# A change to a kernel

A Trainium2 kernel in raw Bass. Each change is traced through the code before it is run; then its result is given, and at the end why.

## The inputs

From the reference program:

~~~python
D_MODEL = 1024
BATCH = 1
SEQ = 256
DEPTH = 2
N_MIXERS = 2
CONV_WIDTH = 3
MLA_HEADS = 8
Q_LORA = 384
KV_LORA = 256
QK_NOPE = 128
QK_ROPE = 64
QK_HEAD = QK_NOPE + QK_ROPE
V_HEAD = 128
ROPE_THETA = 10000.0
ATTN_BLOCK = 128
PEER_HEADS = 8
PEER_KEYS = 128
PEER_EXPERTS = PEER_KEYS * PEER_KEYS
PEER_DKEY = 256
PEER_HALF = PEER_DKEY // 2
PEER_TOPK = 16
PEER_CHUNK = 128
NORM_EPS = 1e-6
kernel_name = "hybrid_shortconv_mla_peer_adaln"
_drawn_inputs = setup_inputs
def setup_inputs(seed: int = 0) -> dict:
    key = jax.random.key(seed)
    ks = jax.random.split(key, 24)
    f32 = jnp.float32
    n_conv = (DEPTH + N_MIXERS - 1) // N_MIXERS
    n_mla = DEPTH // N_MIXERS
    D = D_MODEL
    def nrm(k, shape, std):
        return jax.random.normal(k, shape, f32) * std
    def gain(k, shape):
        return 1.0 + 0.02 * jax.random.normal(k, shape, f32)
    x = jax.random.normal(ks[0], (BATCH, SEQ, D), f32)
    c = jax.random.normal(ks[1], (BATCH, D), f32)
    positions = jnp.broadcast_to(jnp.arange(SEQ, dtype=jnp.int32)[None, :], (BATCH, SEQ))
    return {
        "x": x,
        "c": c,
        "positions": positions,
        "tok_norm": gain(ks[2], (DEPTH, D)),
        "ch_norm": gain(ks[3], (DEPTH, D)),
        "ada_w": nrm(ks[4], (DEPTH, D, 6 * D), 0.5 * D ** -0.5),
        "ada_b": nrm(ks[5], (DEPTH, 6 * D), 0.02),
        "conv_in_w": nrm(ks[6], (n_conv, D, 3 * D), D ** -0.5),
        "conv_w": nrm(ks[7], (n_conv, CONV_WIDTH, D), CONV_WIDTH ** -0.5),
        "conv_out_w": nrm(ks[8], (n_conv, D, D), D ** -0.5),
        "mla_in_w": nrm(ks[9], (n_mla, D, Q_LORA + KV_LORA + QK_ROPE), D ** -0.5),
        "q_a_norm": gain(ks[10], (n_mla, Q_LORA)),
        "kv_a_norm": gain(ks[11], (n_mla, KV_LORA)),
        "q_b_w": nrm(ks[12], (n_mla, Q_LORA, MLA_HEADS * QK_HEAD), Q_LORA ** -0.5),
        "kv_b_w": nrm(ks[13], (n_mla, KV_LORA, MLA_HEADS * (QK_NOPE + V_HEAD)), KV_LORA ** -0.5),
        "q_norm": gain(ks[14], (n_mla, QK_HEAD)),
        "k_norm": gain(ks[15], (n_mla, QK_HEAD)),
        "mla_out_w": nrm(ks[16], (n_mla, MLA_HEADS * V_HEAD, D), (MLA_HEADS * V_HEAD) ** -0.5),
        "peer_q_w": nrm(ks[17], (DEPTH, D, PEER_HEADS * PEER_DKEY), D ** -0.5),
        "peer_subkeys": nrm(ks[18], (DEPTH, PEER_HEADS, 2, PEER_KEYS, PEER_HALF), PEER_HALF ** -0.5),
        "peer_u": nrm(ks[19], (DEPTH, PEER_EXPERTS, D), D ** -0.5),
        "peer_v": nrm(ks[20], (DEPTH, PEER_EXPERTS, D), 0.5),
    }
def setup_inputs(seed=0):
    import zlib
    import numpy as np
    out = dict(_drawn_inputs(seed))
    spreads = {}
    factors = {'tok_norm': 3.017,
     'ch_norm': 19.67,
     'q_a_norm': 8.0,
     'kv_a_norm': 8.0,
     'q_norm': 8.0,
     'k_norm': 8.0}
    for name, (base, spread) in spreads.items():
        noise = np.random.default_rng([zlib.crc32(name.encode()), seed]).standard_normal(out[name].shape)
        drawn = base * np.exp(spread * noise) if base else spread * noise
        out[name] = __import__('jax').numpy.asarray(drawn.astype(out[name].dtype))
    for name, factor in factors.items():
        out[name] = (out[name] * factor).astype(out[name].dtype)
    return out
~~~

## The kernel

This version passes the check below. Parts that the changes do not touch are left out, as marked.

~~~python
from contextlib import ExitStack
import numpy as np
import concourse.bass as bass
from concourse import mybir
F32 = mybir.dt.float32
F32R = mybir.dt.float32r
BF16 = mybir.dt.bfloat16
F16 = mybir.dt.float16
U32 = mybir.dt.uint32
I32 = mybir.dt.int32
ALU = mybir.AluOpType
ACT = mybir.ActivationFunctionType
AX = mybir.AxisListType
P = 128
D = 1024
KB = D // P
T = 256
TT = T // P
HEADS = 8
Q_LORA, KV_LORA, ROPE, NOPE, VH = 384, 256, 64, 128, 128
HALF_ROPE = ROPE // 2
QB, KVB = Q_LORA // P, KV_LORA // P
KEYS, TOPK = 128, 16
PAIRS = 2 * HEADS
SEL = HEADS * TOPK
EPS = 1e-6
QK_HEAD = NOPE + ROPE
RAW = 4
HI, LO = 4, 2
HI_LEAD = HI - 1
ADA = 6
ADA_FIRST = 40
QUART = KEYS // 4
AHEAD = QUART
GT = 16
DUP = 4
AFTER = (1, 2, 3, 5, 6, 7)
SEARCH = [p for h in range(HEADS) for p in [("q", 2 * h), ("q", 2 * h + 1)] + ([("u", AFTER.index(h))] if h in AFTER else [])]
EARLY = len(AFTER)
# ... lines 40 to 46 stand in the diff
    return range((j - SCATTER) * FIRST // n, (j - SCATTER + 1) * FIRST // n)
QUAD = 4
CANDS = 64
CAND_ROWS = ((0, 0, 1, 16), (16, 1, 3, 8), (40, 4, 4, 4), (56, 8, 8, 1))
G_SCALE = 2.0 ** 14
NEG = -3.0e38
C_ID, C_ONE, C_MASK = 0, 128, 256
C_HEAD = 640
C_GROUP = C_HEAD + 15
C_FIRST = C_GROUP + 12
C_SPREAD = C_FIRST + 8
C_FREQ = C_SPREAD + 2 * P
C_N = C_FREQ + 1
V_TOK, V_CH, V_ADAB, V_CONV, V_QA, V_KVA, V_QN, V_KN = 0, 16, 32, 128, 152, 155, 157, 160
V_N = 164
STAGES = [("conv_in", 24), ("conv_out", 8), ("sel0", 22), ("ahead0", 26), ("mix0", 192), ("last0", 32),
          ("mla_in", 7), ("v_b", 2), ("k_b", 4), ("q_b", 6), ("mla_out", 8),
          ("sel1", 22), ("ahead1", 26), ("mix1", 192), ("last1", 32)]
DENSE, _d = {}, 0
for _name, _count in [("conv_in", 24), ("conv_out", 8), ("peer_q0", 16), ("mla_in", 7), ("q_b", 6), ("k_b", 4),
                      ("v_b", 2), ("mla_out", 8), ("peer_q1", 16)]:
    DENSE[_name] = _d
    _d += _count
BASE, _n = {}, 0
for _name, _count in STAGES:
    BASE[_name] = _n
    _n += _count
WIDTHS = {BASE["q_b"] + _j: 2 * Q_LORA for _j in range(6)} | {BASE["k_b"] + _j: 2 * KV_LORA for _j in range(4)}
MLA_ORDER = (3, 4, 5, 6, 0, 1, 2)
PAIRS_IN_ORDER = ("conv_in", "conv_out", "sel0", "mla_in", "mla_out", "sel1")
QB_ORDER = (4, 5, 0, 1, 2, 3)
TWO_PI = 2.0 * np.pi
sq_before = {1: 0, 3: TT}
PI_1 = 6.28125
PI_2 = float(np.float32(np.floor((TWO_PI - PI_1) * 2.0 ** 21) / 2.0 ** 21))
PI_3 = float(np.float32(TWO_PI - PI_1 - PI_2))
ROUND = 12582912.0
def program(nc, xT_in, c_in, pos_in, vec_in, con_in, ada_in, pan_in, key_in, iota_in, u_in, v_in, out):
    ctx = ExitStack()
    with ctx:
# ... lines 87 to 108 left out
        ia_t = sb("ia_t", [P, T * DUP], BF16)
        ib_t = sb("ib_t", [P, T * DUP], BF16)
        g32_t = sb("g32_t", [P, T])
        gh_t = sb("gh_t", [P, T * DUP], F16)
        gl_t = sb("gl_t", [P, T * DUP], F16)
        hot_b = sb("hot_b", [P, 2, KEYS * GT], BF16)
        hot_a = sb("hot_a", [P, 2, QUART * GT], BF16)
        hot_g = sb("hot_g", [P, 2, 2 * QUART * GT], F16)
# ... lines 117 to 129 left out
        most, rest = (lambda a: two(a)[:, :, 0:T - GT]), (lambda a: two(a)[:, :, T - GT:T])
# ... lines 131 to 171 left out
        iota_w = arena[:, 5120:5120 + KEYS * GT // 2].bitcast(BF16)
        eq = [arena[:, a:a + SEL * TOPK].bitcast(BF16) for a in (13312, 3584)]
        g_high, g_low = [arena[:, a:a + T // 2].bitcast(F16) for a in (6144, 6144 + T // 2)]
# ... lines 175 to 248 left out
        idx_copied = sem("chosen_experts_repeated")
# ... lines 250 to 252 left out
        gate_parts = sem("gate_parts_ready")
        gates_spread = sem("gate_parts_repeated")
        gate_copied = sem("turned_gates_copied")
# ... lines 256 to 258 left out
        g_read = sem("gates_copied")
# ... lines 260 to 311 left out
        def _(sp):
# ... lines 313 to 384 left out
            for t in range(TT):
                for g in range(2):
                    sp.wait_ge(yt_added, 4 + 2 * t + g + 1)
                    part = lambda a: a.rearrange("p (k t) -> p k t", t=T)[:, 4 * g:4 * g + 4, t * P:(t + 1) * P]
                    sp.dma_start(part(out), part(xT[:])).then_inc(s_out, 16)
            sp.wait_ge(s_out, 64)
        @block.tensor
        def _(pe):
            def product(bank, slots, col0, kb, act0, acts=norm_act):
                for k in range(kb):
                    w = slice(col0 + k * P, col0 + (k + 1) * P)
# ... lines 396 to 403 left out
            def pair_hi(hi, count, slots, acts, k0, k1, wait=None):
                for p in range(2):
# ... lines 406 to 408 left out
                    for k in range(k0, k1):
                        if p == 0:
                            pe.wait_ge(hi, count + k + 1)
                        w = slice(k * P, (k + 1) * P)
# ... lines 413 to 416 left out
            def pair_lo(lo, count, slots, acts):
                for p, s in enumerate(slots):
                    for k in range(KB):
                        if p == 0:
                            pe.wait_ge(lo, count + k + 1)
                        w = slice(k * P, (k + 1) * P)
# ... lines 423 to 484 left out
            def spread_rstd(n):
                pe.wait_ge(rstd_ready, n)
                for t in range(TT):
                    mm = pe.matmul(STAT[:, T + t * P:T + (t + 1) * P], rstd[:, t:t + 1].broadcast_to([P, P]), ident,
                                   start=True, stop=True)
                mm.then_inc(rstd_spread, 1)
            def busy(bank, count):
                for _ in range(count):
                    pe.matmul(bank[:], zero[:], zero[:].unsqueeze(1).broadcast_to([P, 4, P]), start=True, stop=True)
# ... lines 494 to 503 left out
            def wide_u_panel(l, stage, j, unroll, it, nth, bank):
# ... lines 505 to 507 left out
                for k in range(KB):
                    w, a = slice(k * P, (k + 1) * P), slice(k * T, (k + 1) * T)
# ... lines 510 to 514 left out
            def v_products(slots, par, e, t, halves=range(2)):
                a = slice(e * T + t * P, e * T + (t + 1) * P)
# ... lines 517 to 527 left out
            def scatter_side(l, par, count):
                pe.wait_ge(hot_ready, count)
                pe.wait_ge(g_read, count + 1)
                hb = hot_b[:, par, :].rearrange("p (t b) -> p t b", t=GT)
                hg = hot_g[:, par, :].rearrange("p (t a) -> p t a", t=GT)
                for t in range(GT):
                    o = t % (GT // 2) * 2 * QUART
                    mm = pe.matmul(GB[t // (GT // 2)][:, o:o + 2 * QUART], hb[:, t, :], hg[:, t, :], start=True,
                                   stop=True)
                mm.then_inc(g_done, 1)
            def scatter(l, par, count):
                pe.wait_ge(hot_ready, count)
                pe.wait_ge(g_read, count)
                hb = hot_b[:, par, :].rearrange("p (t b) -> p t b", t=GT)
                hg = hot_g[:, par, :].rearrange("p (t x a) -> p t x a", x=2, t=GT)
                for t in range(GT):
                    for x in range(2):
                        mm = pe.matmul(GB[par][:, t * QUART:(t + 1) * QUART], hb[:, t, :], hg[:, t, x, :],
                                       start=(x == 0), stop=(x == 1))
                mm.then_inc(g_done, 1)
            def peer(l):
                busy(SC[0], 4)
                block_square_sum(2 * l + 2)
                busy(SC[0], 2)
                spread_rstd(2 * l + 2)
                busy(SC[0], 4)
                pe.wait_ge(s_key, 16 * (l + 1))
                def scores(i, h, p):
                    pe.wait_ge(pan_read[l], i + 3)
                    pe.wait_ge(sc_used, 16 * l + 2 * h + p + 1)
                    for t in range(TT):
                        mm = pe.matmul(SC[p][:, t * P:(t + 1) * P], q_sb[:, p, t * P:(t + 1) * P],
                                       keys[:, (2 * h + p) * KEYS:(2 * h + p + 1) * KEYS], start=True, stop=True)
                    mm.then_inc(sc_done, 1)
                for i, (kind, n) in enumerate(SEARCH):
                    if i == 0:
                        first_pair(norm_hi, norm_ready, KB * (2 * l + 1), lambda p: wait_u(l, f"sel{l}", p, 0, 0, p + 1))
                    if i > 1:
                        u_panel(l, f"sel{l}", i, 0, 0, i + 1, PAN[i % 2])
                    if i and SEARCH[i - 1][0] == "q":
                        scores(i - 1, *divmod(SEARCH[i - 1][1], 2))
                def turn(t):
                    pe.wait_ge(dec_done, TT * l + t + 1)
                    for x in range(2):
                        chosen = eq[t].rearrange("p (n j) -> p n j", j=TOPK)[:, x * SEL:(x + 1) * SEL]
                        for j in range(TOPK):
                            pe.matmul(GB[t][:, x * P:(x + 1) * P], chosen[:, :, j], ident_b[:],
                                      start=(j == 0), stop=(j == TOPK - 1))
                    mm = pe.transpose(GB[t][:, 2 * P:3 * P], gate[:, t, :], ident)
                    mm.then_inc(idx_done, 1)
                for j in range(AHEAD - EARLY):
                    if j in TURN:
                        turn(TURN.index(j))
                    u_panel(l, f"ahead{l}", j, 0, 0, len(SEARCH) + 1 + j, PAN[j % 2])
                    for g in groups_after(j) if j >= SCATTER else ():
                        scatter(l, g % 2, 64 * l + g + 1)
                for n in range(4):
                    pe.matmul(YB[n][:], zero[:], act_hi[:, 0:512], start=True, stop=False, skip_group_check=True)
                for q in range(3):
                    with pe.Fori(0, 8) as it:
                        for s in range(2):
                            j = 64 * q + 4 * s
                            wide_u_panel(l, f"mix{l}", j, 8, it, it * 4 + (96 * l + 32 * q + 2 * s + 1), PAN[0])
                            pe.wait_ge(wt_ready, it * 2 + (64 * l + 16 * q + s + 1))
                            v_panel(f"mix{l}", j + 1, 8, it, s, 0)
                            wide_u_panel(l, f"mix{l}", j + 2, 8, it, it * 4 + (96 * l + 32 * q + 2 * s + 2), PAN[1])
                            scatter_side(l, s, it * 2 + (64 * l + 16 * (q + 1) + s + 1))
                            v_panel(f"mix{l}", j + 3, 8, it, s, 1)
                with pe.Fori(0, 7) as it:
                    for s in range(2):
                        pe.wait_ge(wt_ready, it * 2 + (64 * l + 48 + s + 1))
                        v_panel(f"last{l}", 2 * s, 4, it, s, 0)
                        v_panel(f"last{l}", 2 * s + 1, 4, it, s, 1)
                pe.wait_ge(wt_ready, 64 * l + 48 + 14 + 1)
                for e in range(2):
                    v_panel(f"last{l}", e, 4, 7, 0, e)
                def turn_y(t):
                    for g in range(2):
                        pe.wait_ge(y_copied[g], TT * l + t + 1)
                        if t:
                            pe.wait_ge(yt_added, 4 * l + g + 1)
                        for k in range(4):
                            o = t * D + (4 * g + k) * P
                            mm = pe.transpose(GB[g][:, k * P:(k + 1) * P], yrow[:, o:o + P], ident)
                        mm.then_inc(yt_done, 1)
                pe.wait_ge(wt_ready, 64 * l + 48 + 14 + 2)
                slots = []
                for e in range(2):
                    slots.append(wait_split(f"last{l}", 2 + e, 4, 7))
                    mm = v_products(slots[e], 1, e, 0)
                mm.then_inc(y_done, 1)
                for e in range(2):
                    mm = v_products(slots[e], 1, e, 1, (0,))
                mm.then_inc(y_done, 1)
                turn_y(0)
# ... lines 623 to 634 left out
            def spread_latent_rstd(n):
                pe.wait_ge(lat_rstd, n)
                for t in range(TT):
                    mm = pe.matmul(STAT[:, T + t * P:T + (t + 1) * P], rstd[:, 2 * n + t:2 * n + t + 1].broadcast_to([P, P]),
                                   ident, start=True, stop=True)
                mm.then_inc(lat_spread, 1)
            def attention():
# ... lines 642 to 663 left out
                for k in range(KVB):
                    pe.wait_ge(lo_done, ring("v_b", k)[3] + RAW)
                    for n, bank in enumerate(VB):
                        a = slice(n // 2 * P, n // 2 * P + P)
                        w = slice(n % 2 * 512, n % 2 * 512 + 512)
# ... lines 669 to 699 left out
                def spread_key_rstd(n):
                    bank = BC[n]
                    for e in range(2):
                        for t in range(TT):
                            if n == 0:
                                w = rk_rope[:, (2 * t + e) * P:(2 * t + e + 1) * P]
                            else:
                                c = 8 + 8 * t + 2 * (n - 1) + e
                                w = rstd[:, c:c + 1].broadcast_to([P, P])
# ... lines 709 to 799 left out
        def _(act):
            def split_hi(stage, j, unroll=0, it=0):
# ... lines 802 to 805 left out
                nc.scalar.copy(w_hi[:, slot, 0:width], raw[:, slot, 0:width]).then_inc(hi_done, 1)
            def split_act(n, c0, width):
                act.wait_ge(f32_ready, n)
                nc.scalar.copy(act_hi[:, c0:c0 + width], lat[:, c0:c0 + width]).then_inc(act_hi_ready, 1)
            def warm(func):
                nc.scalar.activation(warm_to[:], eps[:], func)
            def squares(t, half=None):
                by_block = lambda a, w: a.rearrange("p (k t) -> p k t", t=w)
                k = slice(0, KB) if half is None else slice(half * KB // 2, (half + 1) * KB // 2)
# ... lines 815 to 826 left out
            def conv_high(k):
# ... lines 828 to 830 left out
                nc.scalar.copy(conv_act[0][k], conv_ps[k]).then_inc(conv_hi, 1)
            def residual_panels(stage, after):
                warm(ACT.Sqrt)
                for i in range(KB):
                    split_hi(*((stage, i + HI_LEAD) if i + HI_LEAD < KB else (after, i + HI_LEAD - KB)))
                    act.wait_ge(evac[stage], i + 3)
                    c = slice(i * T, (i + 1) * T)
# ... lines 838 to 841 left out
            def copy_low(l, stage, j, unroll, it, bank, slot):
                act.wait_ge(pan_done, ring(stage, j, unroll, it)[3] + HI)
                nc.scalar.copy(ring_g[:, bass.ds(slot * T, T)], bank[:, T:2 * T]).then_inc(lo_copied, 1)
            def gelu_sum(slot):
                g = ring_g[:, bass.ds(slot * T, T)]
                nc.scalar.activation(g, g, ACT.Gelu).then_inc(u_gelu, 1)
            def copy_gates(quarter, par, count, token0):
                act.wait_ge(g_done, count + 2)
                g = arena[:, quarter % 2 * QUART * T:(quarter % 2 + 1) * QUART * T].rearrange("p (a t) -> p a t", t=T)
                nc.scalar.copy(g[:, :, bass.ds(token0, GT)], GB[par][:].rearrange("p (t a) -> p a t", a=QUART)
                               ).then_inc(g_read, 1)
            def copy_first(quarter, count, token0):
                act.wait_ge(g_done, count + 2)
                g = arena[:, quarter % 2 * QUART * T:(quarter % 2 + 1) * QUART * T].rearrange("p (a t) -> p a t", t=T)
                for n in range(2):
                    i = nc.scalar.copy(g[:, :, bass.ds(token0 + n * (GT // 2), GT // 2)],
                                       GB[n][:].rearrange("p (t x a) -> p x a t", x=2, a=QUART)[:, 0])
                i.then_inc(g_first, 1)
            def split_weighted(par, count):
                act.wait_ge(w_mul, count)
                nc.scalar.copy(wt_hi[:, par, :], w32[:]).then_inc(wt_hi_ready, 1)
            def peer(l):
                rms_of(2 * l + 2)
                act.sem_inc(pan_read[l], 2)
                normalise(2 * l + 2, l, 3)
                warm(ACT.Gelu)
                for i, (kind, n) in enumerate(SEARCH):
                    split_hi(f"sel{l}", i + HI_LEAD)
                    if kind == "q":
                        act.wait_ge(pan_done, ring(f"sel{l}", i)[3] + HI)
                        nc.scalar.copy(q_sb[:, n % 2, :], PAN[i % 2][:, 0:T]).then_inc(pan_read[l], 1)
                    else:
                        gelu(l, f"sel{l}", i, 0, 0, PAN[i % 2], n)
                def turned(t):
                    act.wait_ge(idx_done, TT * l + t + 1)
                    nc.scalar.mul(g32_t[:, t * P:(t + 1) * P], GB[t][:, 2 * P:3 * P], G_SCALE
                                  ).then_inc(gate_copied, 1)
                    for n, to in enumerate((ia_t, ib_t)):
# ... lines 880 to 891 stand in the diff
                    split_hi(f"ahead{l}", j + HI_LEAD)
                    gelu(l, f"ahead{l}", j, 0, 0, PAN[j % 2], EARLY + j)
                    if j == EXP_AFTER:
                        act.wait_ge(gate_in, l + 1)
                        nc.scalar.copy(keyx, top_i.rearrange("p t n -> p (t n)")).then_inc(keys_cast, 1)
                        nc.scalar.activation(gate, gate, ACT.Exp).then_inc(gate_exp, 1)
                        warm(ACT.Gelu)
                    if j == EXP_AFTER + 3:
                        act.wait_ge(ranks_ready, l + 1)
                        for x, f in enumerate((row_f, col_f)):
                            i = nc.scalar.copy(rank_places(1, x), f[:, SEL:2 * SEL].unsqueeze(2).broadcast_to([P, SEL, QUAD]))
                        i.then_inc(ranks_cast, 1)
                    for g in groups_after(j) if j >= SCATTER else ():
                        copy_gates(0, g % 2, 64 * l + g + 1, g * GT)
                split_weighted(0, 64 * l + 1)
                def split_part(part, ready, count, done):
                    act.wait_ge(ready, count)
                    nc.scalar.copy(part(wt_hi[:, 0, :]), part(w32[:])).then_inc(done, 1)
                def mix_body(q, it, end):
                        for s in range(2):
                            j = 64 * q + 4 * s
                            split_hi(f"mix{l}", j + HI_LEAD, 8, it)
                            copy_low(l, f"mix{l}", j, 8, it, PAN[0], it * 4 + 2 * s)
                            split_hi(f"mix{l}", j + 1 + HI_LEAD, 8, it)
                            act.wait_ge(u_summed, it * 4 + (96 * l + 32 * q + 2 * s + 3))
                            split_hi(f"mix{l}", j + 2 + HI_LEAD, 8, it)
                            gelu_sum(it * 4 + 2 * s)
                            if end and s:
                                split_part(most, w_most, 3 * l + q + 1, wt_hi_most)
                            copy_low(l, f"mix{l}", j + 2, 8, it, PAN[1], it * 4 + (2 * s + 1))
                            copy_first(q + 1, it * 2 + (64 * l + 16 * (q + 1) + s + 1), (it * 2 + s) * GT)
                            if end and s:
                                split_part(rest, w_mul, it * 2 + (64 * l + 16 * q + s + 2), wt_hi_ready)
                            else:
                                split_weighted(1 - s, it * 2 + (64 * l + 16 * q + s + 2))
                            act.wait_ge(u_summed, it * 4 + (96 * l + 32 * q + 2 * s + 4))
                            split_hi(f"mix{l}", j + 3 + HI_LEAD, 8, it)
# ... lines 929 to 966 left out
            nc.scalar.copy(rstd[:, T:2 * T], STAT[:, T:2 * T]).then_inc(rstd0_copied, 1)
# ... lines 968 to 970 left out
            for k in range(KB):
                act.wait_ge(by_rstd, 1 + k * 2 // KB)
                c = slice(k * T, (k + 1) * T)
# ... lines 974 to 992 left out
            def latent_squares(n, k0, blocks):
                act.wait_ge(lat_in, n)
                c = slice(k0 * T, (k0 + blocks) * T)
                nc.scalar.activation(sqn[:, c], lat[:, c], ACT.Square).then_inc(lat_sq, 1)
            def copy_keys(j):
                act.wait_ge(pan_done, ring("k_b", j)[3] + HI)
                c = slice(j * 2 * T, (j + 1) * 2 * T)
                nc.scalar.copy(kn[:, c], PAN[j % 2][:]).then_inc(evac["k_b"], 1)
# ... lines 1001 to 1014 left out
            for k in range(KVB):
                act.wait_ge(f32_ready, k + 1)
                nc.scalar.copy(kv_act[0][k], SC[k][:, 0:T]).then_inc(act_hi_ready, 1)
# ... lines 1018 to 1030 left out
            for k, count in ((0, 2), (2, 2), (1, 3)):
                act.wait_ge(f32_ready, KVB + count)
                nc.scalar.copy(norm_act[0][k], q_lat[k]).then_inc(act_hi_ready, 1)
# ... lines 1034 to 1045 left out
            def nope_squares(p):
                act.wait_ge(evac["q_b"], p + 1)
                c = slice(p * 2 * T, (p + 1) * 2 * T)
# ... lines 1049 to 1070 left out
            for i in range(HEADS + 3):
                if 2 <= i <= HEADS + 1:
                    act.wait_ge(p_tr, i - 1)
                    nc.scalar.copy(pT[:, i % 2, :], TR[i % 2][:, 0:384]).then_inc(p_copied, 1)
# ... lines 1075 to 1081 left out
                if i >= 3:
                    h = i - 3
                    act.wait_ge(o_done, h + 1)
                    nc.scalar.copy(act_hi[:, h * T:(h + 1) * T], (OV, STAT)[h % 2][:, 0:T]).then_inc(o_hi, 1)
# ... lines 1086 to 1088 left out
        def _(pool):
            def split_lo(stage, j, unroll=0, it=0):
# ... lines 1091 to 1097 left out
                pool.tensor_tensor(w_lo[:, lo_slot, 0:width], raw[:, slot, 0:width],
                                   w_hi[:, slot, 0:width].bitcast(F32), ALU.subtract).then_inc(lo_done, 1)
# ... lines 1100 to 1106 left out
            for half in range(2):
                c = slice(half * KB * T // 2, (half + 1) * KB * T // 2)
                by_block = lambda a: a.rearrange("p (k t) -> p k t", t=T)
                pool.tensor_tensor(by_block(act32[:, c]), by_block(xT[:, c]),
                                   rstd[:, T:2 * T].unsqueeze(1).broadcast_to([P, KB // 2, T]), ALU.mult).then_inc(by_rstd, 1)
# ... lines 1112 to 1131 left out
        def _(dve):
            def split_lo(stage, j, unroll=0, it=0):
# ... lines 1134 to 1137 left out
                dve.tensor_tensor(w_lo[:, lo_slot, 0:width], raw[:, slot, 0:width], w_hi[:, slot, 0:width].bitcast(F32),
                                  ALU.subtract).then_inc(lo_done, 1)
# ... lines 1140 to 1165 left out
            def scale_x(n):
                dve.wait_ge(rstd_spread, n)
                for k in range(KB):
                    c = slice(k * T, (k + 1) * T)
                    dve.scalar_tensor_tensor(out=act32[:, c], in0=xT[:, c], scalar=gain[:, k:k + 1], in1=STAT[:, T:2 * T],
                                             op0=ALU.mult, op1=ALU.mult).then_inc(scaled, 1)
            def normalised_lo(n, l, s0):
                sh = mod_col(l, s0)
                for k in range(KB):
                    dve.wait_ge(norm_hi, KB * (n - 1) + k + 1)
                    c = slice(k * T, (k + 1) * T)
                    dve.scalar_tensor_tensor(out=act_lo[:, c], in0=act32[:, c], scalar=mod[:, sh + k:sh + k + 1],
                                             in1=act_hi[:, c].bitcast(F32), op0=ALU.add, op1=ALU.subtract
                                             ).then_inc(norm_ready, 1)
            def add_to_x(stage, l, last_count, between=None):
                for j in range(KB):
                    wait_product(stage, j)
                    xk = xT[:, j * T:(j + 1) * T]
                    dve.scalar_tensor_tensor(out=xk, in0=PAN[j % 2][:, 0:T], scalar=mod[:, mod_col(l, 2) + j:mod_col(l, 2) + j + 1],
                                             in1=xk, op0=ALU.mult, op1=ALU.add).then_inc(evac[stage], 1)
                    if j == 1 and between is not None:
                        between()
                    if j < KB - 1:
                        dve.drain()
                        dve.wait_ge(sq_block, 8 * l + j + 1)
                        sqk = sq[:, j * T:(j + 1) * T]
                        if j == 0:
                            dve.tensor_copy(sq_part, sqk)
                        else:
                            i = dve.tensor_tensor(sq_part if j < KB - 2 else sq_sum, sq_part, sqk, ALU.add)
                i.then_inc(sq_summed, 1)
                dve.drain()
                dve.sem_inc(x_ready, 1)
            def best_first(sets, release=0):
                for src, vals, _, _ in sets:
                    dve.max(vals[:, 0:8], src)
                dve.drain()
                for src, vals, idx, _ in sets:
                    dve.max_index(idx[:, 0:8], vals[:, 0:8], src)
                for i, (src, vals, _, spare) in enumerate(sets):
                    r = dve.match_replace(spare, vals[:, 0:8], src, NEG)
                    if i % TT == TT - 1 and i < release * TT:
                        r.then_inc(sc_used, 1)
                dve.drain()
            def best_second(sets):
                for _, vals, _, spare in sets:
                    dve.max(vals[:, 8:16], spare)
                dve.drain()
# ... lines 1214 to 1219 stand in the diff
                cands = cand.rearrange("p (t n) -> p t n", t=TT)
                def halves(h):
                    return [(SC[p][:, t * P:(t + 1) * P], tops[:, t, p, :],
                             top_i[:, t, (p * HEADS + h) * TOPK:(p * HEADS + h + 1) * TOPK],
                             work[:, (2 * p + t) * P:(2 * p + t + 1) * P]) for p in range(2) for t in tiles]
                def pairs(h):
                    return [(cands[:, t, :], best_v[:, t, h * TOPK:(h + 1) * TOPK],
                             best_p[:, t, h * TOPK:(h + 1) * TOPK], cwork[:, t * CANDS:(t + 1) * CANDS]) for t in tiles]
                def add_halves():
                    for c0, i0, rows, width in CAND_ROWS:
                        dve.tensor_tensor(cands[:, :, c0:c0 + rows * width].rearrange("p t (i j) -> p t i j", j=width),
                                          tops[:, :, 0, i0:i0 + rows].unsqueeze(3).broadcast_to([P, TT, rows, width]),
                                          tops[:, :, 1, 0:width].unsqueeze(2).broadcast_to([P, TT, rows, width]), ALU.add)
                    dve.drain()
                for h in range(HEADS):
                    dve.wait_ge(sc_done, 16 * l + 2 * h + 2)
                    sets = halves(h) + (pairs(h - 1) if h else [])
                    best_first(sets, 2)
                    best_second(sets)
                    add_halves()
                best_first(pairs(HEADS - 1))
                best_second(pairs(HEADS - 1))
                hk = lambda a: a.rearrange("p t (h k) -> p (t h) k", k=TOPK)
                bv = hk(best_v)
                lows = iter(range(POOL_AHEAD, SCATTER + 1))
                def next_lo():
                    split_lo(f"ahead{l}", next(lows))
                dve.tensor_tensor(hk(gate), bv, bv[:, :, 0:1].broadcast_to([P, TT * HEADS, TOPK]), ALU.subtract
                                  ).then_inc(gate_in, 1)
                if l == 0:
                    dve.wait_ge(s_iota, 32)
                    dve.tensor_copy(ident_b[:], ident)
                    dve.tensor_copy(iota[:], iota_w.rearrange("p (b r) -> p b r", r=GT)[:, :, 0])
                    dve.drain()
                rank = best_p.rearrange("p t n -> p (t n)")
                dve.tensor_scalar(dec_u[:, 0, :], rank, 3, None, ALU.logical_shift_right)
                dve.tensor_scalar(dec_u[:, 1, :], rank, 2, None, ALU.logical_shift_right)
                dve.drain()
                dve.tensor_scalar(row_f, dec_u[:, 0, :], 1.0, -1.0, ALU.max, ALU.add)
                dve.drain()
                dve.wait_ge(lo_done, ring(f"ahead{l}", POOL_AHEAD - 1)[3] + RAW)
                next_lo()
                dve.scalar_tensor_tensor(out=row_f, in0=dec_u[:, 1, :], scalar=-6.0, in1=row_f, op0=ALU.add, op1=ALU.max)
                dve.drain()
                dve.scalar_tensor_tensor(out=row_f, in0=rank, scalar=-48.0, in1=row_f, op0=ALU.add, op1=ALU.max)
                dve.drain()
                dve.tensor_scalar(col_f, row_f, 8.0, 8.0, ALU.mult, ALU.add)
                dve.tensor_scalar(from_f, row_f, 4.0, 24.0, ALU.mult, ALU.add)
                dve.drain()
                next_lo()
                dve.scalar_tensor_tensor(out=col_f, in0=row_f, scalar=16.0, in1=col_f, op0=ALU.mult, op1=ALU.min)
                dve.scalar_tensor_tensor(out=from_f, in0=row_f, scalar=48.0, in1=from_f, op0=ALU.add, op1=ALU.min)
                dve.drain()
                dve.tensor_tensor(col_f, col_f, from_f, ALU.min)
                dve.drain()
                dve.tensor_tensor(col_f, rank, col_f, ALU.subtract).then_inc(ranks_ready, 1)
                dve.drain()
                next_lo()
                for x, f in enumerate((row_f, col_f)):
                    dve.tensor_copy(rank_places(0, x), f[:, 0:SEL].unsqueeze(2).broadcast_to([P, SEL, QUAD]))
                dve.wait_ge(gate_exp, l + 1)
                dve.tensor_reduce(esum, hk(gate), AX.X, ALU.add)
                dve.drain()
                dve.reciprocal(esum, esum)
                next_lo()
                dve.drain()
                dve.tensor_tensor(hk(gate), hk(gate), esum.unsqueeze(2).broadcast_to([P, TT * HEADS, TOPK]), ALU.mult)
                for t in tiles:
                    if t == 1:
                        dve.wait_ge(ranks_cast, l + 1)
                    place = dec_f[t].rearrange("p (n r) -> p n r", r=QUAD).unsqueeze(2).broadcast_to(
                        [P, 2 * SEL, TOPK // QUAD, QUAD])
                    ranks = iota[:, 0:TOPK].rearrange("p (j r) -> p j r", r=QUAD).unsqueeze(1).broadcast_to([P, 2 * SEL, TOPK // QUAD, QUAD])
                    dve.tensor_tensor(eq[t].rearrange("p (n j r) -> p n j r", n=2 * SEL, r=QUAD), place, ranks, ALU.is_equal)
                    dve.drain()
# ... lines 1295 to 1312 stand in the diff
            numbers = lambda a0, n: (iota[:, a0:a0 + n].rearrange("p (b r) -> p b r", r=DUP)
                                     .unsqueeze(1).broadcast_to([P, GT, n // DUP, DUP]))
            def second_key_hots(par, count, token0):
                dve.wait_ge(g_done, count)
                dve.tensor_tensor(wide(hot_b[:, par, :]), each(ib_t, KEYS, token0), numbers(0, KEYS), ALU.is_equal)
            def first_key_hots(quarter, par, token0):
                dve.tensor_tensor(wide(hot_a[:, par, :]), each(ia_t, QUART, token0),
                                  numbers(quarter * QUART, QUART), ALU.is_equal)
                dve.drain()
                for x, g in enumerate((gh_t, gl_t)):
                    part = hot_g[:, par, :].rearrange("p (t x a r) -> p t x a r", t=GT, x=2, r=DUP)[:, :, x]
                    i = dve.tensor_tensor(part, wide(hot_a[:, par, :]), each(g, QUART, token0), ALU.mult)
                i.then_inc(hot_ready, 1)
            def add_gates(quarter, nth, token0):
                dve.wait_ge(g_first, nth)
                g = arena[:, quarter % 2 * QUART * T:(quarter % 2 + 1) * QUART * T].rearrange("p (a t) -> p a t", t=T)
                for n in range(2):
                    two = GB[n][:].rearrange("p (t x a) -> p x a t", x=2, a=QUART)
                    to = g[:, :, bass.ds(token0 + n * (GT // 2), GT // 2)]
                    i = dve.tensor_tensor(to, two[:, 1], to, ALU.add)
                i.then_inc(g_read, 1)
            def sum_products(nth, bank, slot):
                dve.wait_ge(lo_copied, nth)
                g = ring_g[:, bass.ds(slot * T, T)]
                dve.tensor_tensor(g, bank[:, 0:T], g, ALU.add).then_inc(u_summed, 1)
            def weigh(slot, key, count, gelus=0):
                dve.drain()
                dve.wait_ge(g_read, count)
                if gelus:
                    dve.wait_ge(u_gelu, gelus)
                dve.tensor_tensor(w32[:], ring_g[:, bass.ds(slot * T, 2 * T)], arena[:, bass.ds(key * T, 2 * T)],
                                  ALU.mult).then_inc(w_mul, 1)
            def weigh_part(part, key, done):
                dve.drain()
                dve.tensor_tensor(part(w32[:]), part(ring_g[:, 0:2 * T]), part(arena[:, key * T:(key + 2) * T]), ALU.mult
                                  ).then_inc(done, 1)
            def split_part(part, hi_done_of_part, count):
                dve.wait_ge(hi_done_of_part, count)
                return dve.tensor_tensor(part(wt_lo[:, 0, :]), part(w32[:]), part(wt_hi[:, 0, :]).bitcast(F32), ALU.subtract)
            def split_weighted(par, count):
                dve.wait_ge(wt_hi_ready, count)
                dve.tensor_tensor(wt_lo[:, par, :], w32[:], wt_hi[:, par, :].bitcast(F32), ALU.subtract
                                  ).then_inc(wt_ready, 1)
            def reduced(out_ap, shift):
                dve.tensor_scalar(angle_b, ang, 1.0 / TWO_PI, shift / TWO_PI, ALU.mult, ALU.add)
                dve.drain()
                dve.tensor_scalar(angle_b, angle_b, ROUND, None, ALU.add)
                dve.drain()
                dve.tensor_scalar(angle_b, angle_b, -ROUND, None, ALU.add)
                dve.drain()
                for part, src, to in ((PI_1, ang, out_ap), (PI_2, out_ap, out_ap), (PI_3, out_ap, angle_a)):
                    dve.scalar_tensor_tensor(out=to, in0=angle_b, scalar=-part, in1=src, op0=ALU.mult, op1=ALU.add)
                    dve.drain()
                if shift:
                    dve.tensor_scalar(angle_a, angle_a, shift, None, ALU.add)
                    dve.drain()
                return dve.tensor_scalar(out_ap, angle_a, 3.1415925, -3.1415925, ALU.min, ALU.max)
# ... lines 1370 to 1380 stand in the diff
                    for s in range(2):
                        j = 64 * q + 4 * s
                        token0 = (it * 2 + s) * GT
                        split_lo(f"mix{l}", j + 1, 8, it)
                        second_key_hots(s, it * 2 + (64 * l + 16 * (q + 1) + s + 1), token0)
                        split_lo(f"mix{l}", j + 2, 8, it)
                        sum_products(it * 4 + (96 * l + 32 * q + 2 * s + 1), PAN[0], it * 4 + 2 * s)
                        if end and s:
                            weigh_part(most, (q + 1) % 2 * QUART, w_most)
                        first_key_hots(q + 1, s, token0)
                        split_lo(f"mix{l}", j + 3, 8, it)
                        if end and s:
                            split_part(most, wt_hi_most, 3 * l + q + 1)
                        if l == 0:
                            ada1_row(it * 2 + (16 * q + s), s)
                        if not (end and s):
                            weigh(it * 4 + (2 * s + 2), it * 4 + (q % 2 * QUART + 2 * s + 2), 64 * l + 16 * (q + 1) + 2)
                        split_lo(f"mix{l}", j + 4, 8, it)
                        sum_products(it * 4 + (96 * l + 32 * q + 2 * s + 2), PAN[1], it * 4 + (2 * s + 1))
                        add_gates(q + 1, it * 2 + (48 * l + 16 * q + s + 1), token0)
                        if end and s:
                            weigh_part(rest, (q + 1) % 2 * QUART, w_mul)
                            split_part(rest, wt_hi_ready, it * 2 + (64 * l + 16 * q + s + 2)).then_inc(wt_ready, 1)
                        else:
                            split_weighted(1 - s, it * 2 + (64 * l + 16 * q + s + 2))
                    if l == 0:
                        modulation(it * 2 + (ADA_FIRST + 16 * q), 2)
                for q in range(3):
                    with dve.Fori(0, 7) as it:
                        mix_body(q, it, False)
                    mix_body(q, 7, True)
                if l == 0:
                    gains(1, V_TOK + KB, 0)
                def last_body(it, end):
                    for s in range(2):
                        split_lo(f"last{l}", 2 * s + 1, 4, it)
                        if not (end and s):
# ... lines 1418 to 1452 left out
            def rotate(a, b, gains_at, by_cos, to, blocks):
                wide = lambda ap: ap.rearrange("p (i t) -> p i t", t=T)
                cs = cosb.unsqueeze(1).broadcast_to([P, blocks, T])
                sn = sinb.unsqueeze(1).broadcast_to([P, blocks, T])
# ... lines 1457 to 1463 left out
                dve.tensor_tensor(to[:, 0:n], by_cos[:, 0:n], b, ALU.subtract)
                return dve.tensor_tensor(to[:, n:2 * n], by_cos[:, n:2 * n], a, ALU.add)
            def attention():
# ... lines 1467 to 1476 left out
                def scale_latent(k, to):
                    dve.scalar_tensor_tensor(out=to, in0=lat[:, k * T:(k + 1) * T], scalar=vec[:, V_QA + k:V_QA + k + 1],
                                             in1=STAT[:, T:2 * T], op0=ALU.mult, op1=ALU.mult).then_inc(f32_ready, 1)
                def latent_lo(n, to, x, hi):
                    dve.wait_ge(act_hi_ready, n)
                    dve.tensor_tensor(to, x, hi.bitcast(F32), ALU.subtract).then_inc(act_ready, 1)
# ... lines 1483 to 1524 left out
                def invert_key_rms():
# ... lines 1526 to 1528 left out
                    dve.tensor_copy(rk_rope.rearrange("p (h r) -> p h r", r=HALF_ROPE),
                                    rstd[:, 8:24].unsqueeze(2).broadcast_to([P, TT * HEADS, HALF_ROPE])).then_inc(key_rstd, 1)
# ... lines 1531 to 1536 left out
                def scale_keys(p):
                    c = slice(p * 2 * T, (p + 1) * 2 * T)
# ... lines 1539 to 1545 left out
                for x in range(2):
                    n = dve.tensor_tensor(spans(rot[:, x * 2 * T:(x + 1) * 2 * T]),
                                          rr[:, x * T:(x + 1) * T].unsqueeze(1).broadcast_to([P, 2, T]),
# ... lines 1549 to 1562 left out
                def output_lo(h):
                    dve.wait_ge(o_hi, h + 1)
                    c = slice(h * T, (h + 1) * T)
                    dve.tensor_tensor(act_lo[:, c], (OV, STAT)[h % 2][:, 0:T], act_hi[:, c].bitcast(F32),
                                      ALU.subtract).then_inc(o_copied, 1)
# ... lines 1568 to 1624 left out
            def conv_low(k):
                dve.wait_ge(conv_hi, k + 1)
                dve.tensor_tensor(conv_act[1][k], conv_ps[k], conv_act[0][k].bitcast(F32), ALU.subtract
# ... lines 1628 to 1690 left out
def kernel(x, c, positions, tok_norm, ch_norm, ada_w, ada_b, conv_in_w, conv_w, conv_out_w,
# ... lines 1692 to 1728 left out
    arrays = {
# ... lines 1730 to 1737 left out
        "key_numbers": np.broadcast_to(np.repeat(np.arange(KEYS), GT), (P, KEYS * GT)).astype(mybir.dt.np(BF16)),
# ... lines 1739 to 1748 left out
~~~

## The check

Each version is built for the chip and then run in the instruction-level simulator with its race detector on. The run must end, and the outputs must be finite and agree with the reference within bounds. A version can fail by a data race, a semaphore race, a deadlock, NaN or inf, wrong values, a read of memory that it has not written, or a refusal by the build. The simulator fills memory that was never written with NaN and refuses most reads of bytes that still belong to an earlier tile. The race detector takes semaphore waits and drains, with what follows from them, as order. Queue order serves between TensorE's matmuls and transposes, except in the row-tile case below; on another engine it does not order a compute instruction's write after an earlier compute instruction's read, whatever the distance. It also counts as data races, when nothing orders them, two engines on one PSUM bank and 32-partition quadrant, reads included; two matmuls from different row tiles of one tiling mode into one bank and quadrant; and two Pool instructions in which different Q7 cores both read or both write the same 16 partitions, the cores being counted from each operand's start partition. A wait on an engine's compute instruction covers its earlier compute instructions. Most reads of SBUF or PSUM bytes last written under another tensor's name are refused, padding included.

## Change 1, to the kernel above

~~~diff
--- before.py
+++ after.py
@@ -40,7 +40,7 @@
 POOL_AHEAD = 6
 EXP_AFTER = 5
 TURN = (11, 13)
-SCATTER = 14
+SCATTER = 13
 FIRST = KEYS // 8
 def groups_after(j):
     n = AHEAD - EARLY - SCATTER
@@ -880,12 +880,11 @@
                         i = nc.scalar.copy(to[:, t * P * DUP:(t + 1) * P * DUP].rearrange("p (t r) -> p t r", r=DUP),
                                            GB[t][:, n * P:(n + 1) * P].unsqueeze(2).broadcast_to([P, P, DUP]))
                     i.then_inc(idx_copied, 1)
-                    if t == TT - 1:
-                        act.wait_ge(gate_parts, l + 1)
-                        for part, to in ((g_high, gh_t), (g_low, gl_t)):
-                            i = nc.scalar.copy(to[:].rearrange("p (t r) -> p t r", r=DUP),
-                                               part.unsqueeze(2).broadcast_to([P, T, DUP]))
-                        i.then_inc(gates_spread, 1)
+                    act.wait_ge(gate_parts, TT * l + t + 1)
+                    for part, to in ((g_high, gh_t), (g_low, gl_t)):
+                        i = nc.scalar.copy(to[:, t * P * DUP:(t + 1) * P * DUP].rearrange("p (t r) -> p t r", r=DUP),
+                                           part[:, t * P:(t + 1) * P].unsqueeze(2).broadcast_to([P, P, DUP]))
+                    i.then_inc(gates_spread, 1)
                 for j in range(AHEAD - EARLY):
                     if j in TURN:
                         turned(TURN.index(j))
@@ -1214,6 +1213,12 @@
                 for _, vals, idx, spare in sets:
                     dve.max_index(idx[:, 8:16], vals[:, 8:16], spare)
                 dve.drain()
+            def gate_part(l, t):
+                c = slice(t * P, (t + 1) * P)
+                dve.wait_ge(gate_copied, TT * l + t + 1)
+                dve.tensor_copy(g_high[:, c], g32_t[:, c])
+                dve.drain()
+                dve.tensor_tensor(g_low[:, c], g32_t[:, c], g_high[:, c], ALU.subtract).then_inc(gate_parts, 1)
             def select(l):
                 tiles = range(TT)
                 tops = topv.rearrange("p (t x n) -> p t x n", t=TT, x=2)
@@ -1295,18 +1300,14 @@
                     next_lo()
                     if t == 0:
                         dve.wait_ge(keys_cast, l + 1)
+                    else:
+                        gate_part(l, 0)
                     grid = eq[t].rearrange("p (g k j) -> p g k j", g=2 * HEADS, k=TOPK)
                     dve.tensor_tensor(grid, grid, keyx[:, t * 2 * SEL:(t + 1) * 2 * SEL].rearrange("p (g j) -> p g j", j=TOPK)
                                       .unsqueeze(2).broadcast_to([P, 2 * HEADS, TOPK, TOPK]), ALU.mult)
                     dve.drain()
                     dve.sem_inc(dec_done, 1)
                     next_lo()
-                next_lo()
-                dve.wait_ge(gate_copied, TT * (l + 1))
-                dve.tensor_copy(g_high, g32_t[:])
-                dve.drain()
-                dve.tensor_tensor(g_low, g32_t[:], g_high, ALU.subtract).then_inc(gate_parts, 1)
-                dve.wait_ge(idx_copied, TT * (l + 1))
             each = lambda a, n, token0: (a[:, bass.ds(token0 * DUP, GT * DUP)].rearrange("p (t r) -> p t r", r=DUP)
                                          .unsqueeze(2).broadcast_to([P, GT, n // DUP, DUP]))
             wide = lambda a: a.rearrange("p (t b r) -> p t b r", t=GT, r=DUP)
@@ -1370,11 +1371,15 @@
             def experts(l):
                 for j in range(SCATTER, AHEAD - EARLY):
                     for g in groups_after(j):
+                        if g % (P // GT) == 0:
+                            dve.wait_ge(idx_copied, TT * l + g // (P // GT) + 1)
                         second_key_hots(g % 2, 64 * l + g + 1, g * GT)
-                        if g == 0:
-                            dve.wait_ge(gates_spread, l + 1)
+                        if g % (P // GT) == 0:
+                            dve.wait_ge(gates_spread, TT * l + g // (P // GT) + 1)
                         first_key_hots(0, g % 2, g * GT)
                     split_lo(*((f"ahead{l}", j + 1) if j + 1 < AHEAD - EARLY else (f"mix{l}", 0)))
+                    if j == SCATTER:
+                        gate_part(l, 1)
                 weigh(0, 0, 64 * l + 16 + 2)
                 split_weighted(0, 64 * l + 1)
                 def mix_body(q, it, end):
~~~

### Trace

1. The hunks, in order.
 - `SCATTER = 14` becomes 13. It feeds `groups_after`, the `j >= SCATTER` guards, the `lows` range and the loop in `experts`.
 - `turned(t)` on ScalarE now waits `gate_parts` at `TT * l + t + 1` and spreads only the 128 tokens of t into `gh_t` and `gl_t`. `gates_spread` rises once per t.
 - A new DVE helper `gate_part(l, t)` waits `gate_copied`, writes half t of `g_high` and `g_low`, and raises `gate_parts`.
 - `select` calls `gate_part(l, 0)` inside t == 1. It loses one `next_lo()`, the whole-width split, and the wait `idx_copied` ≥ TT * (l + 1).
 - `experts` waits `idx_copied` and `gates_spread` only when g % 8 == 0, and calls `gate_part(l, 1)` at the end of j == 13.

2. Group schedule. AHEAD − EARLY = 32 − 6 = 26, so n = 13. `(j - SCATTER) * FIRST // n` gives j=13: group 0; j=14: group 1; j=15: 2; j=16: 3; j=17: 4 and 5; j=20: 8; j=25: 14 and 15. All sixteen groups are covered once, and PE, ACT and DVE use the same function.

3. Does the removed `next_lo()` leave the iterator short or over? `range(POOL_AHEAD, SCATTER + 1)` is 6 to 13, eight values. Calls: four before the loop over t, then two per t, eight in all. `experts` starts with `split_lo(ahead, 14)` at j=13. The counts agree.

4. Deadlock around the first tile? DVE at t=1 takes lo 12, then waits `gate_copied` 2l+1. That needs PE `turn(0)` at j=11, which needs `dec_done` 2l+1, raised at the end of t=0, and panels up to 10, whose lo parts precede. ACT `turned(0)` raises `gate_copied` before it waits `gate_parts`. DVE raises `gate_parts` next, then `dec_done` 2l+2. `turn(1)` at j=13 then runs. In `experts` j=13, DVE needs only `idx_copied` and `gates_spread` 2l+1, both from `turned(0)`. `split_lo(ahead, 14)` needs hi panel 14, split by ACT at j=11 (HI_LEAD is 3). `gate_part(l, 1)` needs `turned(1)`'s first instruction. No cycle appears.

5. New operand legality: `gate_part` slices 128 columns of SBUF tensors; the spread writes 512 columns of `gh_t` from 128 broadcast by 4. Those shapes match. `g_high` is written by DVE for half t before ACT reads half t, under `gate_parts`. Group 0 to 7 read tokens 0 to 127, whose spread is awaited at g=0; groups 8 to 15 read the rest, awaited at g=8. Data reads of `ia_t`, `ib_t`, `gh_t` and `gl_t` are ordered.

6. Arena overlap. `copy_gates` writes arena columns a * 256 + token. At a=24 this is 6144 to 6399, which is `g_high` and `g_low`. Half 1 of `g_high` is 6208 to 6271, tokens 64 to 127, first written by group 4. PE's scatter 4 waits `g_read` 64l+5, which covers the copy of group 2 on ACT and everything before it, `turned(1)` included; ACT's copy 4 follows PE. The early group 0 touches only 6144 to 6159 at that row, read by `turned(0)`. This place closes. `eq[1]`, 3584 to 5631, is read by PE's `turn(1)`, and ACT's copies follow PE's `g_done`, so that closes too.

7. The PSUM banks. `turn(t)` writes `GB[t]`; `turned(t)` reads `GB[t]` on ACT: first columns 256 to 383 (`gate_copied`), then 0 to 127 and 128 to 255 (`idx_copied`). `scatter` writes `GB[par]`, all 512 columns. Group 0 takes `GB[0]`: its `hot_ready` follows DVE's wait on `gates_spread` 2l+1, after ACT's reads of `GB[0]`. Safe.

8. Group 1 takes `GB[1]`. What orders PE's scatter 1 after ACT's two index reads of `GB[1]` in `turned(1)`? The old code ended `select` with `idx_copied` ≥ 2(l+1), covering both. Now the wait at g=1 is skipped, since 1 % 8 is not 0.
 - `hot_ready` 64l+2: DVE reached it after `gate_part(l, 1)`, which waits `gate_copied` 2l+2. That increment is on the `nc.scalar.mul`, before the `ia_t` and `ib_t` copies. It orders the gate read only.
 - `second_key_hots` waits `g_done` 64l+2, and scatter waits `g_read` 64l+2.

9. Does `g_read` 64l+2 imply an ACT copy? `weigh(0, 0, 64 * l + 16 + 2)` expects all sixteen copies at 18, and `scatter_side` at its first trip waits 18 with sixteen copies issued; so the count starts at 2. Scatter 1 with l=0 waits 2, already there. With l=1 it waits 66 = 2 + 64, the end of layer 0. Neither names `copy_gates(0)` of this layer. `g_done` has the same offset (`count + 2`). No order comes from these.

10. Does the panel between them order it? `u_panel` 14 gets nth = 22 + 1 + 14 = 37. With `sem_inc(pan_read[l], 2)`, 37 is reached by the read of ahead panel 12, which ACT does before `turned(1)`. `u_panel`'s own body is left out, but hi panel 14 is split at ACT's j=11, and lo panel 14 is split on DVE before `gate_part(l, 1)`. Nothing there follows the index copies of `turned(1)`. Scatter 2 would wait `g_read` 3 and so cover them; scatter 1 does not.

11. So PE writes all of `GB[1]`, partitions 0 to 127, with ACT's reads of `GB[1][:, 0:256]` unordered before it. The Trainium skill's PSUM page says two engines on one bank and quadrant collide without arbitration. The likely delay on DVE is long, so values may well survive, but the detector asks for a semaphore chain. It occurs in both layers.

12. Weighing: no deadlock, count or shape fault was found. The certain defect is the missing `idx_copied` 2l+2 before group 1's scatter. The forecast is a data race on `GB[1]` between TensorE and ScalarE.

Verdict before the run: it fails with a data race (chance of passing: 7 in 100).

### Result

The version failed with a data race.

~~~text
PsumBankConflict: PSUM bank conflict (core 0): PE WRITE(bank7) and the earlier Activation READ(bank7) both use PSUM bank 7, partitions 0-31, and nothing orders them: the earlier instruction is Activation instruction #168 and engine PE is only synchronized with Activation instructions through #166.
Prior Instruction I-9126 : ACT TensorCopy out=[dt.bfloat16@ib_t_set+512:[[1024, 128], [1, 512]]] in=[dt.float32@bank7_set+128:[[512, 128], [1, 128], [0, 4]]]  update:S[chosen_experts_repeated]++1
Current Instruction I-3484 :  PE Matmult wait:S[gates_copied]>=2 out=[dt.float32@bank7_set:[[512, 128], [1, 32]]] in=[dt.float16@hot_g_set+1024:[[2048, 128], [1, 32]], dt.bfloat16@hot_b_set+2048:[[4096, 128], [1, 128]]] start_tensor_calc=True stop_tensor_calc=False tile_size=(128, 128) tile_position=(0, 0) 
~~~

## Trying a fix

Step 8 found this fault: the Activation read of bank 7 is the `ib_t` copy for t = 1, and the PE write is scatter 1, whose `gates_copied` >= 2 is already met. DVE must pass `idx_copied` 2l+2 before group 1's `hot_ready`; waiting right after `gate_part(l, 1)` supplies that.

~~~diff
--- before.py
+++ after.py
@@ -1381,4 +1381,5 @@
                     if j == SCATTER:
                         gate_part(l, 1)
+                        dve.wait_ge(idx_copied, TT * (l + 1))
                 weigh(0, 0, 64 * l + 16 + 2)
                 split_weighted(0, 64 * l + 1)
~~~

`hot_ready` 64l+2 now follows both index copies of `turned(1)`, so scatter 1 is ordered after every read of `GB[1]`, in both layers. ScalarE raises `idx_copied` before it waits `gate_parts`, and `turn(1)` precedes scatter 0, so the wait adds no cycle and changes no count. The remaining risk is a second fault: `gate_part(l, 0)` now writes arena columns from 6144 before `select` ends, and the arena's other tenants are largely in left-out lines. Chance of passing: 88 in 100.

The patched version passed the check.

The run confirms that waiting for `idx_copied` before group 1 orders the accesses that the detector reported; the patched version was not run on a chip. The patch cures the fault. It gives up the overlap of DVE's group-1 `second_key_hots` with the end of ScalarE's index copies, and makes the `idx_copied` wait at group 8 redundant. The wait could also stand between group 1's `second_key_hots` and `first_key_hots`, which raises `hot_ready`. The try's "DVE must pass" is too strict: TensorE could itself wait for `idx_copied` 2l+2 before scatter 1, with DVE's wait at group 8 kept for its own reads.

## Why change 1 failed

Of an engine's compute instructions, a semaphore raised on one of them orders only the raising instruction and those before it, and two engines' accesses to one bank and quadrant must be ordered whatever columns are touched. The rule is the check's and that of the Trainium skill's PSUM page: the chip does not arbitrate, raises `PSUM_COLLISION`, and can return wrong reads. Before the change, the wait at the end of `select` put every `hot_ready` after all of `turned(1)`'s PSUM reads. Whether the accesses overlap on a chip was not run.

The trace in hindsight. Step 8 decided it, and it holds: `gate_copied` sits on the mul, ahead of the two index copies. Steps 9 and 10 closed the other routes. The `g_read` start of 2 recounts from `weigh`'s 64l + 18 after sixteen copies, and panel 14's 37 is 22 + 1 + 14.

Step 10 leans on the left-out bodies of `u_panel` and `gelu`; the message's "#166" agrees with its conclusion. Step 11's "values may well survive" is a guess, not run, and the message does not show the race in the second layer. The patched version, which keeps the new schedule, bears out steps 3 to 6 for this check only.

To carry over. When one wait for all tiles is split into waits per tile, list every PSUM bank that the old wait also freed for rewriting, and check that the first write into each bank still follows its last reader, not merely an earlier read on that engine.
